# A change to a kernel

A Trainium2 kernel in Tile. Each change is traced through the code before it is run; then its result is given, and at the end why.

## The inputs

From the reference program:

~~~python
D_MODEL = 2048
BATCH = 1
SEQ = 256
DEPTH = 4
CHUNK = 64
Q_BLOCK = 128
N_MIXERS = 3
N_A = (DEPTH + 2) // 3
N_B = (DEPTH + 1) // 3
N_C = DEPTH // 3
PLE_DIM = 256
ROPE_THETA = 10000.0
EPS = 1e-6
DA_HEAD_DIM = 128
DA_V_DIM = 2 * DA_HEAD_DIM
DA_HEADS = D_MODEL // DA_V_DIM
DA_WIDTH = DA_HEADS * DA_V_DIM
MLA_NOPE = 128
MLA_ROPE = 64
MLA_V = 128
MLA_HEADS = D_MODEL // MLA_V
MLA_Q_RANK = 512
MLA_KV_RANK = 512
MLA_WIDTH = MLA_HEADS * MLA_V
LRU_WIDTH = D_MODEL
LRU_BLOCKS = 8
LRU_BLOCK = LRU_WIDTH // LRU_BLOCKS
CONV_WIDTH = 4
LRU_C = 8.0
kernel_name = "hybrid_diffattn_mla_rglru_streaming"
F32 = jnp.float32
~~~

The reference program's inputs, by name, type and shape:

~~~text
x: float32 [1, 256, 2048]
p: float32 [4, 1, 256, 256]
positions: int32 [1, 256]
norm_gain: float32 [4, 2048]
a_w_in: float32 [2, 2048, 8192]
a_q_norm: float32 [2, 128]
a_k_norm: float32 [2, 128]
a_lambda_q1: float32 [2, 128]
a_lambda_k1: float32 [2, 128]
a_lambda_q2: float32 [2, 128]
a_lambda_k2: float32 [2, 128]
a_sub_norm: float32 [2, 256]
a_w_out: float32 [2, 2048, 2048]
b_w_in: float32 [1, 2048, 3136]
b_cq_norm: float32 [1, 512]
b_ckv_norm: float32 [1, 512]
b_w_uq: float32 [1, 512, 3072]
b_w_ukv: float32 [1, 512, 4096]
b_q_nope_norm: float32 [1, 128]
b_q_rope_norm: float32 [1, 64]
b_k_nope_norm: float32 [1, 128]
b_k_rope_norm: float32 [1, 64]
b_w_out: float32 [1, 2048, 2048]
c_w_in: float32 [1, 2048, 4096]
c_conv_w: float32 [1, 4, 2048]
c_conv_b: float32 [1, 2048]
c_w_a: float32 [1, 8, 256, 256]
c_b_a: float32 [1, 2048]
c_w_x: float32 [1, 8, 256, 256]
c_b_x: float32 [1, 2048]
c_lambda: float32 [1, 2048]
c_w_out: float32 [1, 2048, 2048]
ple_norm: float32 [4, 2048]
ple_w_gate: float32 [4, 2048, 2048]
ple_w_proj: float32 [4, 256, 2048]
~~~

## The kernel

This version passes the check below. Parts that the changes do not touch are left out, as marked.

~~~python
import math
from contextlib import ExitStack
import concourse.bass as bass
import concourse.tile as tile
from concourse import mybir
from concourse._compat import with_exitstack
from concourse.masks import make_identity
F32 = mybir.dt.float32
F32R = mybir.dt.float32r
I32 = mybir.dt.int32
AF = mybir.ActivationFunctionType
ALU = mybir.AluOpType
AX = mybir.AxisListType
PSUM = bass.MemoryType.PSUM
D = 2048
NT = 256
DEPTH = 4
KT = D // 128
EPS = 1e-6
NEG = -1e30
MAGIC = 12582912.0
V_NORM = 0
V_PLE = V_NORM + 64
V_CONVW = V_PLE + 64
V_CONVB = V_CONVW + 64
V_BA = V_CONVB + 16
V_BX = V_BA + 16
V_LAM = V_BX + 16
V_CQ = V_LAM + 16
V_CKV = V_CQ + 4
V_QN = V_CKV + 4
V_KN = V_QN + 1
V_INV = V_KN + 1
V_POS = V_INV + 64
V_N = V_POS + 2
def two_pi_parts():
    parts = []
    e = 96
    rest = 497805226624462170461043889244
    for _ in range(5):
        top = rest.bit_length() - 12
        m = rest >> top
        parts.append(float(m) * 2.0 ** (top - e))
        rest -= m << top
    return parts
class Build:
    VERBOSE = False
    RAW = 4
    def __init__(self, ctx, tc, A, out):
        self.tc, self.nc, self.A, self.out = tc, tc.nc, A, out
        pool = lambda name, bufs=1, **kw: ctx.enter_context(tc.tile_pool(name=name, bufs=bufs, **kw))
# ... lines 52 to 54 left out
        self.wk = pool("work")
# ... lines 56 to 58 left out
        self.X = [self.cp.tile([128, KT, 512], F32R, name=f"X{i}") for i in range(2)]
        self.units = []
# ... lines 61 to 71 left out
    def unit(self, src, n, run, need=((), ())):
        self.units.append([src, n, run, need])
    def weave(self, u, n):
        self.woven[u] = n
    def order(self):
        u = 0
        while u < len(self.units):
            n = self.woven.get(u, 1)
            self.seq += [(v, i) for i in range(2) for v in range(u, u + n)]
            u += n
    def dma(self, i, cuts=1, between=None):
        if i < len(self.seq):
            u, j = self.seq[i]
            src, n = self.units[u][0:2]
            h = n // 2
            r = self.raw_p.tile([128, 1024], F32, tag="raw", name="raw")
            for o in range(0, h, h // cuts):
                a = j * h + o
                self.nc.sync.dma_start(out=r[:, o:o + h // cuts], in_=src[:, a:a + h // cuts])
                if between is not None and o == 0:
                    between()
            self.raws[i] = r
    def half(self, i):
        return self.units[self.seq[i][0]][1] // 2
    def prep_hi(self, i, cuts=1):
        if i < len(self.seq):
            h = self.half(i)
            wh = self.w_p.tile([128, 1024], F32R, tag="wh", name="wh")
            for o in range(0, h, h // cuts):
                s = slice(o, o + h // cuts)
                self.nc.scalar.activation(out=wh[:, s], in_=self.raws[i][:, s], func=AF.Copy)
            self.preps[i] = [wh]
    def prep_lo(self, i, cuts=1, between=None):
        if i < len(self.seq):
            h = self.half(i)
            wl = self.w_p.tile([128, 1024], F32R, tag="wl", name="wl")
# ... lines 108 to 117 left out
    def kview(w, n):
        return lambda k: w[:, k * n:(k + 1) * n]
    def spawn(self, gen):
        self.side.append(gen)
    def set(self, name):
        self.flags[name] = self.it
    def ready(self, name):
        return self.flags.get(name, 1 << 30) < self.it
# ... lines 126 to 144 left out
    def run_gens(gens):
        for g in list(gens):
            try:
                next(g)
            except StopIteration:
                gens.remove(g)
# ... lines 151 to 166 left out
    def post(self, fn, need=None):
        self.posts.append((need, fn()))
    def mm(self, out, lhsT, rhs, start, stop):
        self.nc.tensor.matmul(out=out, lhsT=lhsT, rhs=rhs, start=start, stop=stop)
    def bank(self):
        return self.ps_m.tile([128, 512], F32, tag="mm", name="mm")
    def sbank(self):
        return self.ps_s.tile([128, 512], F32, tag="sd", name="sd")
    def small(self, n, tag):
        return self.sm.tile([128, n], F32, tag=tag, name=tag)
    def a_half(self, ps, i, wh, wl, X):
        h, l = self.kview(wh, 128), self.kview(wl, 128)
        for k in range(8):
            x = X[:, 8 * i + k, :]
            if i == 1 and k == 7:
                self.mm(ps[:, 0:256], l(k), x[:, 0:256], False, False)
                self.mm(ps[:, 0:512], h(k), x, False, True)
            else:
                self.mm(ps[:, 0:512], h(k), x, i == 0 and k == 0, False)
                self.mm(ps[:, 0:256], l(k), x[:, 0:256], False, False)
    def a_half_flat(self, ps, i, wh, wl, X):
        h, l = self.kview(wh, 128), self.kview(wl, 128)
        for k in range(8):
            x = X[:, 8 * i + k, :]
            self.mm(ps[:, 0:256], h(k), x[:, 256:512], i == 0 and k == 0, False)
            self.mm(ps[:, 0:256], l(k), x[:, 0:256], False, False)
            self.mm(ps[:, 0:256], h(k), x[:, 0:256], False, i == 1 and k == 7)
    def a_unit(self, src, X, done, need=((), ()), first=None, flat=False):
        st = {}
        def run(i, wh, wl):
            if i == 0:
                if first is not None:
                    first()
                st["ps"] = self.bank()
            (self.a_half_flat if flat else self.a_half)(st["ps"], i, wh, wl, X)
            if i == 1:
                done(st["ps"])
        self.unit(src, 2048, run, need)
    def b_half(self, ps, wh, wl, X, k0, first, last):
        h, l = self.kview(wh, 512), self.kview(wl, 512)
        for k in range(2):
            for tt in range(2):
                xh = X[:, k0 + k, tt * 128:tt * 128 + 128]
                xl = X[:, k0 + k, 256 + tt * 128:256 + tt * 128 + 128]
                self.mm(ps[tt], xl, h(k), first and k == 0, False)
                self.mm(ps[tt], xh, h(k), False, False)
                self.mm(ps[tt], xh, l(k), False, last and k == 1)
    def split(self, X, k, src, gain=None, n=1, e=None):
        nc = self.nc
        if n == 1 and len(src.shape) == 2:
            hi, lo = X[:, k, 0:256], X[:, k, 256:512]
        else:
            hi, lo = X[:, k:k + n, 0:256], X[:, k:k + n, 256:512]
        if gain is None:
            nc.scalar.activation(out=hi, in_=src, func=AF.Copy)
            nc.vector.tensor_tensor(out=lo, in0=src, in1=hi.bitcast(F32), op=ALU.subtract)
        else:
            if e is None:
                nc.scalar.activation(out=hi, in_=src, func=AF.Copy, scale=gain)
            else:
                e.tensor_scalar(out=hi, in0=src, scalar1=gain, scalar2=None, op0=ALU.mult)
            nc.vector.scalar_tensor_tensor(
                out=lo, in0=src, scalar=gain, in1=hi.bitcast(F32), op0=ALU.mult, op1=ALU.subtract)
    def rsqrt(self, y, v):
        self.nc.gpsimd.tensor_tensor(out=y, in0=v, in1=self.nhalf[:, 0:v.shape[1]], op=ALU.pow)
    def acc_sq(self, acc, src, first, e=None):
        nc = self.nc
        if first:
            nc.scalar.activation(out=acc, in_=src, func=AF.Square)
        else:
            t = self.wk.tile([128, 256], F32, tag="sq", name="sq", bufs=2)
            nc.scalar.activation(out=t, in_=src, func=AF.Square)
            (e or nc.gpsimd).tensor_tensor(out=acc, in0=acc, in1=t, op=ALU.add)
    def token_rstd(self, acc, n, key):
        nc = self.nc
        ps = self.sbank()
        for tt in range(2):
            self.mm(ps[:, tt:tt + 1], acc[:, tt * 128:tt * 128 + 128], self.ones[:, 0:1], True, True)
        v, y = (self.small(2, s) for s in ("ncv", "ncy" + key))
        nc.vector.tensor_scalar(out=v, in0=ps[:, 0:2], scalar1=1.0 / n, scalar2=EPS, op0=ALU.mult, op1=ALU.add)
        self.rsqrt(y, v)
        return y
    def norm_rows(self, acc, n, flag):
        nc = self.nc
        y = self.token_rstd(acc, n, "r")
        r = self.wk.tile([128, 256], F32, tag="rstdB", name="rstdB", bufs=2)
        for tt in range(2):
# ... lines 254 to 256 left out
        ps = self.sbank()
# ... lines 258 to 261 left out
    def norm_cols(self, acc, n, key, flag):
        y = self.token_rstd(acc, n, key)
        y2 = self.small(2, "nc2" + key)
        self.nc.gpsimd.tensor_tensor(out=y2, in0=y, in1=y, op=ALU.mult)
        setattr(self, "rs_" + key, (y, y2))
        self.flags[flag] = self.it - 1
        return
        yield
    def setup(self):
        nc, A = self.nc, self.A
        cp = self.cp
        self.hT = cp.tile([128, KT, NT], F32, name="hT")
        self.vec = cp.tile([128, V_N], F32, name="vec")
        self.ident = cp.tile([128, 128], F32, name="ident")
        self.ones = cp.tile([128, 128], F32, name="ones")
        self.cos = cp.tile([128, 2, 64], F32, name="cos")
        self.sin = cp.tile([128, 2, 64], F32, name="sin")
        self.pos_i = self.vec[:, V_POS:V_POS + 2].bitcast(I32)
        self.inv = self.vec[:, V_INV:V_INV + 64]
        self.CS = cp.tile([128, 4, 2, 128], F32, name="CS")
        self.nhalf = cp.tile([128, 16], F32, name="nhalf")
# ... lines 283 to 312 left out
    def warm(self, n):
        ps = self.sbank()
        for _ in range(n):
            self.mm(ps[:, 0:128], self.ones, self.ones, True, True)
    def first_split(self, a, b, e=None):
        for k in range(a, b):
            self.split(self.X[0], k, self.hT[:, k, :], self.vec[:, k:k + 1], e=e)
            self.set(("x", 0, k))
    def first_rest(self):
        for a in (6, 10, 14):
            self.first_split(a, min(a + 4, KT))
            yield
    def load_xt(self):
        i = len(self.xt)
        t = self.wk.tile([128, 1024], F32, tag="ABDD"[i], name="xt", bufs=(1, 1, 2, 2)[i])
        self.nc.sync.dma_start(out=t, in_=self.A["xt"][i])
        self.xt.append(t)
# ... lines 330 to 351 left out
        self.rs_h = (y, y2)
        self.set("rs0")
    def new_acc(self):
        return self.wk.tile([128, 256], F32, tag="acc", name="acc", bufs=2)
    def load_da_rows(self, j):
        self.rows = self.wk.tile([128, 1024], F32, tag="C", name="rows")
        self.nc.sync.dma_start(out=self.rows, in_=self.A["da_rows"][j:j + 1, :].to_broadcast([128, 1024]))
    def trig(self):
        nc = self.nc
        v = nc.vector
        tr = self.wk.tile([128, 5, 128], F32, tag="G", name="trig", bufs=2)
# ... lines 363 to 367 left out
        for tt in range(2):
# ... lines 369 to 392 left out
    def rope_tables(self, idx, gain, half):
        v = self.nc.gpsimd
        st = 64 // half
        C = self.CS[:, 2 * idx, :, 0:2 * half]
        S = self.CS[:, 2 * idx + 1, :, 0:2 * half]
# ... lines 398 to 406 left out
    def rope(self, o, src, idx, tt, nb, half, tmp):
        v = self.nc.vector
        d = 2 * half
        C = self.CS[:, 2 * idx, tt, 0:d].unsqueeze(1).to_broadcast([128, nb, d])
        S = self.CS[:, 2 * idx + 1, tt, 0:d]
        s1 = S[:, 0:half].unsqueeze(1).to_broadcast([128, nb, half])
        s2 = S[:, half:d].unsqueeze(1).to_broadcast([128, nb, half])
        v.tensor_tensor(out=tmp[:, :, 0:half], in0=src[:, :, half:d], in1=s1, op=ALU.mult)
        v.tensor_tensor(out=tmp[:, :, half:d], in0=src[:, :, 0:half], in1=s2, op=ALU.mult)
        v.tensor_tensor(out=o, in0=src, in1=C, op=ALU.mult)
        v.tensor_tensor(out=o, in0=o, in1=tmp, op=ALU.add)
    def da_consts(self, j, layer):
# ... lines 419 to 426 left out
        t = self.wk.tile([128, 2, 128], F32, tag="sq", name="lamt", bufs=2)
# ... lines 428 to 434 left out
        self.sub = self.wk.tile([128, 256], F32, tag="sub", name="sub")
        v.tensor_scalar(out=self.sub, in0=r[:, 768:1024], scalar1=1.0 - lam_init, scalar2=None, op0=ALU.mult)
        self.set(f"dac{layer}")
    def da_layer(self, j, layer, X, Y):
        W = self.A["a_w_in"]
        st = {}
        for hp in range(4):
            for part in "qkvg":
                for c in range(4):
                    g = (hp * 4 + "qkvg".index(part)) * 4 + c
                    def run(i, wh, wl, hp=hp, part=part, c=c):
                        if c == 0 and i == 0:
                            st["ps"] = [self.bank(), self.bank()]
                            if hp == 0 and part == "q":
                                self.spawn(self.da_consts(j, layer))
                        self.b_half(st["ps"], wh, wl, X, 4 * c + 2 * i, c == 0 and i == 0, c == 3 and i == 1)
                        if c == 3 and i == 1:
                            ps = st["ps"]
                            if part == "q":
                                self.keys += 1
                                self.hpst = {"key": self.keys}
                                self.spawn(self.da_attn(layer, hp, self.hpst, Y))
                            f = {"q": self.da_qk, "k": self.da_qk, "v": self.da_v, "g": self.da_g}[part]
                            self.spawn(f(layer, part, self.hpst, ps))
                    need = [[("x", layer, 4 * c + 2 * i + 1)] for i in range(2)] if hp == 0 and part == "q" else ((), ())
                    self.unit(W[j * 64 + g], 2048, run, need)
    def sumsq(self, ps, nb, d, out):
        nc = self.nc
        for tt in range(2):
            t = self.wk.tile([128, nb * d], F32, tag="r0", name="sqt", bufs=2)
            nc.scalar.activation(out=t, in_=ps[tt][:, 0:nb * d], func=AF.Square)
            nc.vector.tensor_reduce(out=out[:, tt * nb:tt * nb + nb], in_=t.rearrange("p (b d) -> p b d", d=d),
                                    axis=AX.X, op=ALU.add)
    def block_inv(self, ss, nb, d, rs, name, mul2=1.0):
        p = self.nc.gpsimd
        rs1, rs2 = (r.unsqueeze(2).to_broadcast([128, 2, nb]) for r in rs)
        w, y = (self.small(2 * nb, s) for s in ("biv", name))
        blocks = lambda x: x.rearrange("p (t b) -> p t b", t=2)
        p.tensor_tensor(out=blocks(w), in0=blocks(ss), in1=rs2, op=ALU.mult)
        p.tensor_scalar(out=w, in0=w, scalar1=1.0 / (d * mul2), scalar2=EPS / mul2, op0=ALU.mult, op1=ALU.add)
        self.rsqrt(y, w)
        p.tensor_tensor(out=blocks(y), in0=blocks(y), in1=rs1, op=ALU.mult)
        return y
    def transposes(self, dst, srcs, scale=None):
        nc = self.nc
        nb = dst.shape[1]
        for b0 in range(0, nb, 2):
# ... lines 482 to 487 left out
            src = ps.rearrange("p (b t) -> p b t", b=2)
            if scale is None:
                nc.scalar.activation(out=o, in_=src, func=AF.Copy)
            else:
                nc.scalar.activation(out=o, in_=src, func=AF.Copy, scale=scale)
    def da_qk(self, layer, part, st, ps):
        nc = self.nc
# ... lines 495 to 498 left out
        idx = 0 if part == "q" else 1
        inv = self.block_inv(ss, 4, 128, self.rs_h, "inv" + part, 2.0 ** -7 if part == "q" else 1.0)
        st["inv" + part] = inv
        rot = self.wk.tile([128, 2, 4, 128], F32, tag="G", name="rot", bufs=2)
        o = [rot[:, 0], rot[:, 1]]
        for tt in range(2):
            tmp = self.wk.tile([128, 4, 128], F32, tag="r3", name="rtmp")
# ... lines 506 to 508 left out
        if part == "k":
            for tt in range(2):
                nc.gpsimd.tensor_tensor(out=o[tt], in0=o[tt], op=ALU.mult,
                                        in1=inv[:, tt * 4:tt * 4 + 4].unsqueeze(2).to_broadcast([128, 4, 128]))
        yield
        yield
        T = self.wk.tile([128, 4, 256], F32, tag="A" if part == "q" else "B", name=part + "T")
        self.transposes(T, [x.rearrange("p b d -> p (b d)") for x in o])
        st[part + "T"] = T
        self.flags[st["key"], part] = self.it
    def da_v(self, layer, part, st, ps):
        V = self.wk.tile([128, 2, 512], F32, tag="C", name="V")
        for tt in range(2):
            self.nc.scalar.activation(out=V[:, tt, :], in_=ps[tt], func=AF.Copy, scale=self.rs_h[0][:, tt:tt + 1])
        st["V"] = V
        self.flags[st["key"], "v"] = self.it
        return
        yield
    def da_g(self, layer, part, st, ps):
        g = self.wk.tile([128, 2, 512], F32, tag="D", name="sg", bufs=2)
        for tt in range(2):
            self.nc.scalar.activation(out=g[:, tt, :], in_=ps[tt], func=AF.Silu, scale=self.rs_h[0][:, tt:tt + 1])
        for tt in range(2):
            x = g[:, tt, :].rearrange("p (h e) -> p h e", h=2)
            self.nc.vector.tensor_tensor(out=x, in0=x, in1=self.sub.unsqueeze(1).to_broadcast([128, 2, 256]),
                                         op=ALU.mult)
        st["g"] = g
        self.flags[st["key"], "g"] = self.it
        return
        yield
    def softmax_part(self, ps, E, nk, blocks, s, nb, scale=None, scales=None):
        nc, v = self.nc, self.nc.vector
        n = len(blocks)
        P = ps[:, 0:n * nk].rearrange("p (b k) -> p b k", k=nk)
        v.memset(P[0:64, :, nk - 64:nk], NEG)
# ... lines 544 to 546 left out
        if scales is None:
            v.tensor_scalar(out=nb_, in0=mx, scalar1=-scale, scalar2=None, op0=ALU.mult)
        else:
            v.scalar_tensor_tensor(out=nb_, in0=mx, scalar=-1.0, in1=scales, op0=ALU.mult, op1=ALU.mult)
        for i, b in enumerate(blocks):
            nc.scalar.activation(out=E[:, b, 0:nk], in_=P[:, i, :], func=AF.Exp, bias=nb_[:, i:i + 1],
                                 scale=scale if scales is None else scales[:, i:i + 1], accum_out=s[:, b:b + 1])
    def da_attn(self, layer, hp, st, Y):
        nc, v = self.nc, self.nc.vector
# ... lines 556 to 560 left out
        E0 = self.wk.tile([128, 4, 128], F32, tag="E0", name="E0")
        E1 = self.wk.tile([128, 4, 256], F32, tag="E1", name="E1")
        ps = self.sbank()
        for b in range(4):
            self.mm(ps[:, b * 128:b * 128 + 128], qT[:, b, 0:128], kT[:, b, 0:128], True, True)
        self.softmax_part(ps, E0, 128, range(4), s[:, 0:4], 0, scales=inv[:, 0:4])
        yield
        for b0 in (0, 2):
            ps = self.sbank()
            for b in (0, 1):
                self.mm(ps[:, b * 256:b * 256 + 256], qT[:, b0 + b, 128:256], kT[:, b0 + b, :], True, True)
            self.softmax_part(ps, E1, 256, (b0, b0 + 1), s[:, 4:8], 0, scales=inv[:, 4 + b0:6 + b0])
            yield
        rec = self.small(8, "srec")
        v.reciprocal(out=rec, in_=s)
        cc = self.small(4, "cc")
        sv = s.rearrange("p (a c) -> p a c", c=2)
        rv = rec.rearrange("p (a c) -> p a c", c=2)
        v.scalar_tensor_tensor(out=cc, in0=sv[:, :, 0], scalar=self.nlam, in1=rv[:, :, 1], op0=ALU.mult, op1=ALU.mult)
        for j in range(2):
            for tt, E in ((0, E0), (1, E1)):
                v.scalar_tensor_tensor(out=E[:, 2 * j, :], in0=E[:, 2 * j + 1, :], scalar=cc[:, 2 * tt + j:2 * tt + j + 1],
                                       in1=E[:, 2 * j, :], op0=ALU.mult, op1=ALU.add)
        yield
        WT = self.wk.tile([128, 2, 384], F32, tag="P", name="WT")
        for j in range(2):
            ps = self.sbank()
            nc.tensor.transpose(ps[:, 0:128], E0[:, 2 * j, :], self.ident)
            nc.tensor.transpose(ps[:, 128:256], E1[:, 2 * j, 0:128], self.ident)
            nc.tensor.transpose(ps[:, 256:384], E1[:, 2 * j, 128:256], self.ident)
            nc.scalar.activation(out=WT[:, j, :], in_=ps[:, 0:384], func=AF.Copy)
        yield
        while not self.ready((key, "v")):
            yield
        V = st["V"]
        o = [self.sbank(), self.sbank()]
        so = self.small(4, "so")
        for j in range(2):
            e = slice(j * 256, j * 256 + 256)
            self.mm(o[0][:, e], WT[:, j, 0:128], V[:, 0, e], True, True)
        for j in range(2):
            e = slice(j * 256, j * 256 + 256)
            self.mm(o[1][:, e], WT[:, j, 128:256], V[:, 0, e], True, False)
            self.mm(o[1][:, e], WT[:, j, 256:384], V[:, 1, e], False, True)
        for tt in range(2):
            for j in range(2):
                t = self.wk.tile([128, 256], F32, tag="sq", name="osq", bufs=2)
                nc.scalar.activation(out=t, in_=o[tt][:, j * 256:j * 256 + 256], func=AF.Square,
                                     accum_out=so[:, 2 * tt + j:2 * tt + j + 1])
        w, y = (self.small(4, n) for n in ("ow", "oy"))
        r0 = rv[:, :, 0]
        g_ = nc.gpsimd
        g_.tensor_tensor(out=w, in0=so, in1=r0, op=ALU.mult)
        g_.tensor_tensor(out=w, in0=w, in1=r0, op=ALU.mult)
        g_.tensor_scalar(out=w, in0=w, scalar1=1.0 / 256, scalar2=EPS, op0=ALU.mult, op1=ALU.add)
        self.rsqrt(y, w)
        g_.tensor_tensor(out=y, in0=y, in1=r0, op=ALU.mult)
        yield
        while not self.ready((key, "g")):
            yield
        g = st["g"]
        for tt in range(2):
            for j in range(2):
                e = slice(j * 256, j * 256 + 256)
                v.scalar_tensor_tensor(out=g[:, tt, e], in0=o[tt][:, e], scalar=y[:, 2 * tt + j:2 * tt + j + 1],
                                       in1=g[:, tt, e], op0=ALU.mult, op1=ALU.mult)
        yield
        for f0 in (0, 2):
            ps = self.sbank()
            for f in range(2):
                for tt in range(2):
                    nc.tensor.transpose(ps[:, f * 256 + tt * 128:f * 256 + tt * 128 + 128],
                                        g[:, tt, (f0 + f) * 128:(f0 + f + 1) * 128], self.ident)
            self.split(Y, 4 * hp + f0, ps.rearrange("p (f t) -> p f t", f=2), n=2)
        self.set(("y", layer, hp))
    def mla_layer(self, layer, X, Y):
        A = self.A
        nc, v = self.nc, self.nc.vector
        XC = Y[:, 8:16, :]
        ms = {}
        def a_unit(src, fn, flag, need=((), ()), first=None):
            self.a_unit(src, X, lambda ps: self.post(lambda: fn(ps), flag), need, first)
        def lat(m):
            def fn(ps):
                c = self.fold(ps, "cl")
                v.tensor_tensor(out=c, in0=c, in1=self.rstdB, op=ALU.mult)
                yield
                if m < 8:
                    col = V_CQ + m
                    self.split(XC, m, c, self.vec[:, col:col + 1])
                    self.set(("xc", m))
                    key = "q" if m < 4 else "kv"
                    if m % 4 == 0:
                        ms["acc" + key] = self.new_acc()
                    self.acc_sq(ms["acc" + key], c, m % 4 == 0)
                    if m % 4 == 3:
                        self.pre.append(self.norm_cols(ms["acc" + key], 512, "c" + key, "rsc" + key))
                else:
                    self.spawn(self.mla_kpe(c))
            return fn
        def gate(m):
            def fn(ps):
                if m % 4 == 0:
                    ms["sg"] = self.wk.tile([128, 4, 256], F32, tag="D", name="sgT", bufs=2)
                    ms["sgs", m // 4] = ms["sg"]
                c = self.fold(ps, "cl")
                v.tensor_tensor(out=c, in0=c, in1=self.rstdB, op=ALU.mult)
                sg = ms["sg"]
                yield
                nc.scalar.activation(out=sg[:, m % 4, :], in_=c, func=AF.Silu)
                if m % 4 == 3:
                    self.set(("sg", m // 4))
# ... lines 673 to 677 left out
        def proj(src, k0, fn):
            st = {}
            def run(i, wh, wl):
                if i == 0:
                    st["ps"] = [self.bank(), self.bank()]
                self.b_half(st["ps"], wh, wl, XC, k0 + 2 * i, i == 0, i == 1)
                if i == 1:
                    self.spawn(fn(st["ps"]))
            self.unit(src, 2048, run, [[("xc", k0 + 3)], ()])
        def hg(i):
            def start(ps):
                self.spawn(self.mla_attn(i, ms, Y))
                return self.mla_nope(ps, i, "q", ms)
            proj(A["b_uq"][[0, 2, 3, 5][i]], 0, start)
            if i % 2 == 0:
                proj(A["b_uq"][[1, 0, 4][i]], 0, lambda ps: self.mla_pe(ps, i, ms))
            proj(A["b_ukv"][2 * i], 4, lambda ps: self.mla_nope(ps, i, "k", ms))
            proj(A["b_ukv"][2 * i + 1], 4, lambda ps: self.mla_v(ps, i, ms))
        def gates(r):
            for m in r:
                a_unit(A["b_gate"][m], gate(m), f"rs{layer}")
# ... lines 699 to 707 left out
    def fold(self, ps, tag):
        c = self.wk.tile([128, 256], F32, tag=tag, name=tag, bufs=2)
        self.nc.scalar.activation(out=c, in_=ps[:, 256:512], func=AF.Copy)
        self.nc.vector.tensor_tensor(out=c, in0=ps[:, 0:256], in1=c, op=ALU.add)
        return c
    def mla_consts(self):
        nc, v = self.nc, self.nc.vector
        self.qkg = self.small(1, "qkg")
        v.tensor_tensor(out=self.qkg, in0=self.vec[:, V_QN:V_QN + 1], in1=self.vec[:, V_KN:V_KN + 1], op=ALU.mult)
        r = self.wk.tile([128, 128], F32, tag="sub", name="mrows")
        nc.gpsimd.dma_start(out=r, in_=self.A["mla_rows"].to_broadcast([128, 128]))
        yield
        yield
        self.rope_tables(0, r[:, 0:64], 32)
        self.rope_tables(1, r[:, 64:128], 32)
        self.set("mlac")
    def mla_kpe(self, c):
        nc, v = self.nc, self.nc.vector
        yield
        ps = self.sbank()
        for tt in range(2):
            nc.tensor.transpose(ps[:, tt * 128:tt * 128 + 128], c[:, tt * 128:tt * 128 + 128], self.ident)
        src = ps[:, 0:256].rearrange("p (t d) -> p t d", t=2)[:, :, 0:64]
        kp3 = self.wk.tile([128, 3, 2, 64], F32, tag="E0", name="kp3")
# ... lines 732 to 738 left out
        z = self.wk.tile([128, 2, 2, 128], F32, tag="r3", name="kpz")
# ... lines 740 to 742 left out
        for tt in range(2):
# ... lines 744 to 750 left out
        ps = self.sbank()
# ... lines 752 to 755 left out
        self.kpeT = self.wk.tile([128, 2, NT], F32, tag="xp", name="kpeT")
        nc.scalar.activation(out=self.kpeT.rearrange("p e t -> p (e t)"), in_=ps, func=AF.Copy)
        self.set("kpe")
    def mla_nope(self, ps, i, part, ms):
# ... lines 760 to 767 left out
        x = self.wk.tile([128, 2, 512], F32, tag="G", name="nope", bufs=2)
        for tt in range(2):
            nc.scalar.activation(out=x[:, tt, :], in_=ps[tt], func=AF.Copy)
        yield
        for tt in range(2):
# ... lines 773 to 776 left out
        T = self.wk.tile([128, 4, 256], F32, tag="A" if part == "q" else "B", name=part + "nT")
# ... lines 778 to 780 left out
    def mla_pe(self, ps, i, ms):
# ... lines 782 to 787 left out
        rot = self.wk.tile([128, 2, 8, 64], F32, tag="G", name="prot", bufs=2)
        o = [rot[:, 0], rot[:, 1]]
        for tt in range(2):
            nc.scalar.activation(out=o[tt], in_=ps[tt].rearrange("p (b d) -> p b d", d=64), func=AF.Copy)
        for tt in range(2):
            yield
            tmp = self.wk.tile([128, 8, 64], F32, tag="r3", name="ptmp")
# ... lines 795 to 798 left out
        T = self.wk.tile([128, 4, 256], F32, tag="H", name="peT")
# ... lines 800 to 803 left out
    def mla_v(self, ps, i, ms):
        while not self.ready("rsckv"):
            yield
        V = self.wk.tile([128, 2, 512], F32, tag="C", name="mV")
        for tt in range(2):
            self.nc.scalar.activation(out=V[:, tt, :], in_=ps[tt], func=AF.Copy, scale=self.rs_ckv[0][:, tt:tt + 1])
        ms["v", i] = V
        self.set(("v", i))
    def mla_attn(self, i, ms, Y):
        nc, v = self.nc, self.nc.vector
        scale = 192.0 ** -0.5
# ... lines 815 to 819 left out
        E0 = self.wk.tile([128, 4, 128], F32, tag="E0", name="mE0")
        E1 = self.wk.tile([128, 4, 256], F32, tag="E1", name="mE1")
        def scores1(h0):
            ps = self.sbank()
            for h in (h0, h0 + 1):
                o = ps[:, (h - h0) * 256:(h - h0) * 256 + 256]
                self.mm(o, qT[:, h, 128:256], kT[:, h, :], True, False)
                self.mm(o, pT[:, ph + h // 2, 128:256], kp[:, h % 2, :], False, True)
            self.softmax_part(ps, E1, 256, (h0, h0 + 1), s[:, 4:8], 0, scale=scale)
        rec = self.small(8, "srec")
        def normalise(h0):
            for tt, E in ((0, E0), (1, E1)):
                c = slice(tt * 4 + h0, tt * 4 + h0 + 2)
                v.reciprocal(out=rec[:, c], in_=s[:, c])
                for h in (h0, h0 + 1):
                    v.tensor_scalar(out=E[:, h, :], in0=E[:, h, :], scalar1=rec[:, tt * 4 + h:tt * 4 + h + 1],
                                    scalar2=None, op0=ALU.mult)
        PT = self.wk.tile([128, 4, 384], F32, tag="P", name="PT")
        def transpose_p(h0):
            for h in (h0, h0 + 1):
                ps = self.sbank()
                nc.tensor.transpose(ps[:, 0:128], E0[:, h, :], self.ident)
                nc.tensor.transpose(ps[:, 128:256], E1[:, h, 0:128], self.ident)
                nc.tensor.transpose(ps[:, 256:384], E1[:, h, 128:256], self.ident)
                nc.scalar.activation(out=PT[:, h, :], in_=ps[:, 0:384], func=AF.Copy)
        ps = self.sbank()
# ... lines 846 to 862 left out
        V, sg = ms["v", i], ms["sgs", i]
# ... lines 864 to 874 left out
    def lru_layer(self, layer, X, Y, tags):
        A = self.A
        nc, v = self.nc, self.nc.vector
        ls = {}
        def a_unit(src, fn, need=((), ()), first=None):
            self.a_unit(src, X, lambda ps: self.post(lambda: fn(ps), f"rs{layer}"), need, first)
        def xb(m):
            def fn(ps):
                i = m % 4
                if i == 0:
                    ls["xc"] = self.wk.tile([128, 4, 256], F32, tag="A" if (m // 4) % 2 else "B", name="xc")
                    ls["XC"] = [self.wk.tile([128, 2, 512], F32R, tag=t, name="XC") for t in "HP"]
                if m % 2 == 0:
                    ls["xp"] = self.wk.tile([128, 2, 260], F32, tag="xp", name="xp")
                xp = ls["xp"][:, m % 2, :]
                t = self.wk.tile([128, 256], F32, tag="cl", name="xt", bufs=2)
                v.memset(xp[:, 0:3], 0.0)
                nc.scalar.activation(out=t, in_=ps[:, 256:512], func=AF.Copy)
                v.tensor_tensor(out=t, in0=ps[:, 0:256], in1=t, op=ALU.add)
                v.tensor_tensor(out=xp[:, 3:259], in0=t, in1=self.rstdB, op=ALU.mult)
                xc, XC = ls["xc"][:, i, :], ls["XC"]
                yield
                cw = V_CONVW + 4 * m
                nc.scalar.activation(out=xc, in_=xp[:, 3:259], func=AF.Identity, scale=self.vec[:, cw + 3:cw + 4],
                                     bias=self.vec[:, V_CONVB + m:V_CONVB + m + 1])
                for jj in (2, 1, 0):
                    v.scalar_tensor_tensor(out=xc, in0=xp[:, jj:jj + 256], scalar=self.vec[:, cw + jj:cw + jj + 1],
                                           in1=xc, op0=ALU.mult, op1=ALU.add)
                yield
                self.split(XC[i // 2], i % 2, xc)
                self.set(("XC", m))
            return fn
        def gate(m):
            def fn(ps):
                if m % 4 == 0:
                    ls["z", m // 4] = self.wk.tile([128, 4, 256], F32, tag="C" if m < 12 else "G", name="z",
                                                       bufs=1 if m < 12 else 2)
                c = self.fold(ps, "cl")
                v.tensor_tensor(out=ls["z", m // 4][:, m % 4, :], in0=c, in1=self.rstdB, op=ALU.mult)
                self.set(("z", m))
                return
                yield
            return fn
        def ax(P):
            banks = {}
            def run(g, wh, wl):
                h, l = (x.rearrange("p (a k n) -> p a k n", a=2, k=2) for x in (wh, wl))
                XC = ls["XC"]
                for a in range(2):
                    ps = banks[g, a] = self.sbank()
                    for jt in range(2):
                        o = ps[:, jt * 256:jt * 256 + 256]
                        c = slice(jt * 128, jt * 128 + 128)
                        for k in range(2):
                            X2 = XC[g][:, k, :]
                            self.mm(o, h[:, a, k, c], X2[:, 0:256], k == 0, False)
                            self.mm(o, h[:, a, k, c], X2[:, 256:512], False, False)
                            self.mm(o, l[:, a, k, c], X2[:, 0:256], False, k == 1)
                if g == 0:
                    return
                xc = ls["xc"]
                def fn():
                    ri = [self.wk.tile([128, 4, 256], F32, tag="E1" if a == 0 else "D", name="ri", bufs=1 if a == 0 else 2) for a in range(2)]
                    for (g, a), ps in sorted(banks.items(), key=lambda b: b[0][1]):
                        if (g, a) == (0, 1):
                            yield
                        for jt in range(2):
                            m = 4 * P + 2 * g + jt
                            col = (V_BA if a == 0 else V_BX) + m
                            nc.scalar.activation(out=ri[a][:, 2 * g + jt, :], in_=ps[:, jt * 256:jt * 256 + 256],
                                                 func=AF.Sigmoid, bias=self.vec[:, col:col + 1])
                    self.spawn(self.lru_scan(P, ri[0], ri[1], xc, ls, Y))
                self.post(fn)
            self.unit(A["c_ax"][P], 2048, run, [[("XC", 4 * P + 3)], ()])
        self.weave(len(self.units), 3)
        for P in range(4):
            n0 = (0, 0, 0, 0)[P]
            n1 = (2, 2, 2, 2)[P]
            for m in range(4 * P, 4 * P + n0):
                a_unit(A["c_gate"][m], gate(m))
            for m in range(4 * P, 4 * P + 4):
                need = [[("x", layer, 7)], [("x", layer, 15)]] if m < 3 else ((), ())
                a_unit(A["c_xb"][m], xb(m), need, (lambda: self.spawn(self.lru_consts())) if m == 0 else None)
            for m in range(4 * P + n0, 4 * P + n1):
                a_unit(A["c_gate"][m], gate(m))
# ... lines 960 to 965 left out
    def lru_consts(self):
# ... lines 967 to 971 left out
        nc.vector.tensor_tensor(out=z, in0=n, in1=lam, op=ALU.max)
        nc.scalar.activation(out=z, in_=z, func=AF.Exp, scale=-1.0)
        v.tensor_scalar(out=t, in0=z, scalar1=2.0, scalar2=None, op0=ALU.add)
        nc.vector.reciprocal(out=t, in_=t)
# ... lines 976 to 988 left out
    def lru_scan(self, P, r, ig, xc, ls, Y):
        nc, v = self.nc, self.nc.vector
        a = self.wk.tile([128, 4, 256], F32, tag="G", name="a", bufs=2)
        for i in range(4):
            m = 4 * P + i
            nc.scalar.activation(out=a[:, i, :], in_=r[:, i, :], func=AF.Exp, scale=self.c8n[:, m:m + 1])
        for i in range(4):
            m = 4 * P + i
            nc.scalar.activation(out=r[:, i, :], in_=r[:, i, :], func=AF.Tanh, scale=self.c8p[:, m:m + 1])
        nc.gpsimd.tensor_tensor(out=ig, in0=ig, in1=xc, op=ALU.mult)
        b = xc
        v.tensor_tensor(out=b, in0=a, in1=a, op=ALU.mult)
        yield
        v.scalar_tensor_tensor(out=b, in0=b, scalar=1.0, in1=r, op0=ALU.add, op1=ALU.mult)
        nc.scalar.activation(out=b, in_=b, func=AF.Sqrt)
        yield
        v.tensor_tensor(out=b, in0=b, in1=ig, op=ALU.mult)
        for i in range(4):
            v.tensor_tensor_scan(out=r[:, i, :], data0=a[:, i, :], data1=b[:, i, :], initial=0.0,
                                 op0=ALU.mult, op1=ALU.add)
        z = None
        for a, b in ((0, 4),) if P < 3 else ((0, 3), (3, 4)):
            while not self.ready(("z", 4 * P + b - 1)):
                yield
            z = ls["z", P][:, a:b, :]
            nc.scalar.activation(out=z, in_=z, func=AF.Silu)
            if P < 3:
                yield
            v.tensor_tensor(out=z, in0=z, in1=r[:, a:b, :], op=ALU.mult)
            if P < 3 or a == 0:
                yield
            self.split(Y, 4 * P + a, z, n=b - a)
        self.set(("y", 2, P))
    def ple_proj(self, layer, i, tag, bufs):
        nc = self.nc
        held = []
        def run(j, h, l):
            held.append((h, l))
            if j == 0:
                return
            (wh, wl) = zip(*held)
            if i == 0:
                self.pw = [None] * 4
            banks = []
            for b in range(2):
                ps = self.bank()
                banks.append(ps)
                for e in range(2):
                    o = ps[:, e * 256:e * 256 + 256]
                    c = slice((2 * b + e) * 128, (2 * b + e + 1) * 128)
                    for k in range(2):
                        self.mm(o, wh[k][:, c], self.XP[:, k, 0:256], k == 0, False)
                        self.mm(o, wh[k][:, c], self.XP[:, k, 256:512], False, False)
                        self.mm(o, wl[k][:, c], self.XP[:, k, 0:256], False, k == 1)
            def fn():
                pw = self.pw[i] = self.wk.tile([128, 4, 256], F32, tag=tag, name="pw", bufs=bufs)
                for b in range(2):
                    nc.scalar.activation(out=pw[:, 2 * b:2 * b + 2, :].rearrange("p a t -> p (a t)"),
                                         in_=banks[b], func=AF.Copy)
                self.set(("pw", layer, i))
                return
                yield
            self.post(fn)
        self.unit(self.A["ple_w_proj"][4 * layer + i], 1024, run, [(), [("xp", layer)]])
    def load_p(self, layer, tag, bufs, wait):
        pr = self.wk.tile([128, 2, 256], F32, tag="r3", name="praw")
        self.nc.sync.dma_start(out=pr, in_=self.A["p"][layer])
        for _ in range(wait):
            yield
        self.XP = self.wk.tile([128, 2, 512], F32R, tag=tag, name="XP", bufs=bufs)
        for k in range(2):
            self.split(self.XP, k, pr[:, k, :])
        self.set(("xp", layer))
    def out_proj(self, layer, W, Y, X, mid):
        nc, v = self.nc, self.nc.vector
        st = {}
        if layer % 3 == 2:
            self.weave(len(self.units), 3)
        for m in range(KT):
            def done(ps, m=m):
                def fn():
                    if m == 0:
                        st["acc"] = self.new_acc()
                    hk = self.hT[:, m, :]
                    v.tensor_tensor(out=hk, in0=ps[:, 0:256], in1=hk, op=ALU.add)
                    v.tensor_tensor(out=hk, in0=ps[:, 256:512], in1=hk, op=ALU.add)
                    yield
                    col = V_PLE + 16 * layer + m
                    self.split(X, m, hk, self.vec[:, col:col + 1])
                    self.acc_sq(st["acc"], hk, m == 0)
                    self.set(("h", layer, m))
                    if m == KT - 1:
                        self.pre.append(self.norm_rows(st["acc"], D, f"ple{layer}"))
                self.post(fn)
            self.a_unit(W[m], Y, done, [[("y", layer, i) for i in r] for r in ((0, 1), (2, 3))])
            if m in mid:
                self.ple_proj(layer, *mid[m])
    def ple(self, layer, X, Xn):
        nc, v = self.nc, self.nc.vector
        st = {}
        self.weave(len(self.units), 3)
        for m in range(KT):
            flat = layer == DEPTH - 1 and m == KT - 1
            def done(ps, m=m, flat=flat):
                def fn():
                    if m == 0:
                        st["acc"] = self.new_acc()
                    hk = self.hT[:, m, :]
                    last = m == KT - 1
                    if flat:
                        c = self.wk.tile([128, 256], F32, tag="cl", name="cl", bufs=2)
                        v.tensor_tensor(out=c, in0=ps[:, 0:256], in1=self.rstdB, op=ALU.mult)
                    else:
                        c = self.fold(ps, "cl")
                        v.tensor_tensor(out=c, in0=c, in1=self.rstdB, op=ALU.mult)
                    if not last:
                        yield
                    nc.scalar.activation(out=c, in_=c, func=AF.Sigmoid)
                    p = v if last else nc.gpsimd
                    p.tensor_tensor(out=c, in0=c, in1=self.pw[m // 4][:, m % 4, :], op=ALU.mult)
                    p.tensor_tensor(out=hk, in0=hk, in1=c, op=ALU.add)
                    if not last:
                        yield
                    if layer == DEPTH - 1:
                        nc.sync.dma_start(out=self.out[:, m, :], in_=hk)
                        return
                    if m < KT - 2:
                        yield
                    col = V_NORM + 16 * (layer + 1) + m
                    self.split(Xn, m, hk, self.vec[:, col:col + 1])
                    self.set(("x", layer + 1, m))
                    self.acc_sq(st["acc"], hk, m == 0, v if last else None)
                    if last:
                        if (layer + 1) % 3 == 0:
                            self.pre.append(self.norm_cols(st["acc"], D, "h", f"rs{layer + 1}"))
                        else:
                            self.pre.append(self.norm_rows(st["acc"], D, f"rs{layer + 1}"))
                self.post(fn, f"ple{layer}")
            need = [[("h", layer, 7)], [("h", layer, 15), ("pw", layer, 3)]] if m < 3 else ((), ())
            self.a_unit(self.A["ple_w_gate"][layer * KT + m], X, done, need, flat=flat)
    def at_first(self, u0, fn):
        run0 = self.units[u0][2]
        def run(i, wh, wl):
            if i == 0:
                fn()
            run0(i, wh, wl)
        self.units[u0][2] = run
    def build(self):
        A = self.A
        x, y = self.X
        nA = 0
        for layer in range(DEPTH):
            u0 = len(self.units)
            kind = layer % 3
            tags = {0: [("A", 1), ("B", 1), ("G", 2), ("G", 2)], 1: [("A", 1), ("B", 1), ("G", 2), ("E1", 1)],
                    2: [("B", 1), ("C", 1), ("D", 2), ("A", 1)]}[kind]
            if kind == 0:
                self.da_layer(nA, layer, x, y)
                W = A["a_w_out"][nA * KT:(nA + 1) * KT]
                if layer > 0:
                    self.at_first(u0, lambda nA=nA: self.load_da_rows(nA))
                nA += 1
            elif kind == 1:
                self.mla_layer(layer, x, y)
                W = A["b_w_out"]
            else:
                self.lru_layer(layer, x, y, tags)
                W = A["c_w_out"]
            u1 = len(self.units) - (4, 4, 6)[kind]
            xp = (("H", 1, 2), ("G", 2, 2), ("H", 1, 1))[kind]
            if kind < 2:
                for i in range(4):
                    self.ple_proj(layer, i, *tags[i])
            self.out_proj(layer, W, y, x, {3: (3, *tags[3])} if kind == 2 else {})
            self.at_first(u1, lambda layer=layer, xp=xp: self.spawn(self.load_p(layer, *xp)))
            self.ple(layer, x, y)
            x, y = y, x
        self.order()
        with self.tc.manual_schedule():
# ... lines 1168 to 1171 left out
def trunk_kernel(ctx: ExitStack, tc: tile.TileContext, A, out):
    Build(ctx, tc, A, out).build()
def _stat(w):
    import numpy as np
    k, m = w.shape
    return np.ascontiguousarray(w.reshape(k // 128, 128, m // 128, 128).transpose(2, 1, 0, 3)).reshape(m // 128, 128, k)
def _mov(w):
    import numpy as np
    k, m = w.shape
    return np.ascontiguousarray(
        w.reshape(k // 512, 4, 128, m // 512, 512).transpose(3, 0, 2, 1, 4)).reshape(m // 512, k // 512, 128, 2048)
def _cols(v):
    import numpy as np
    return np.ascontiguousarray(v.reshape(-1, 128).T)
# ... lines 1186 to 1233 left out
def kernel(**inputs):
# ... lines 1235 to 1239 left out
    A = {n: nc.dram_tensor(f"in_{n}", v.shape, mybir.dt.from_np(v.dtype), kind="ExternalInput").ap()
         for n, v in arrays.items()}
    out = nc.dram_tensor("out_0", (128, KT, NT), F32, kind="ExternalOutput").ap()
# ... lines 1243 to 1248 left out
~~~

## The check

Each version is built for the chip and then run in the instruction-level simulator with its race detector on. The run must end, and the outputs must be finite and agree with the reference within bounds. A version can fail by a data race, a semaphore race, a deadlock, NaN or inf, wrong values, a read of memory that it has not written, or a refusal by the build. The simulator fills memory that was never written with NaN and refuses most reads of bytes that still belong to an earlier tile. Tile gives a tile its slot at its first write; tiles of one tag take their slots in the order in which the code first writes them, while other ready work may be reordered; a deadlock over slots is found when the kernel is built.

## Change 1, to the kernel above

~~~diff
--- before.py
+++ after.py
@@ -517,9 +517,12 @@
         st[part + "T"] = T
         self.flags[st["key"], part] = self.it
     def da_v(self, layer, part, st, ps):
-        V = self.wk.tile([128, 2, 512], F32, tag="C", name="V")
-        for tt in range(2):
-            self.nc.scalar.activation(out=V[:, tt, :], in_=ps[tt], func=AF.Copy, scale=self.rs_h[0][:, tt:tt + 1])
+        V = [self.wk.tile([128, 2, 512], F32R, tag=t, name="V") for t in "CH"]
+        for tt in range(2):
+            r = self.rs_h[0][:, tt:tt + 1]
+            self.nc.scalar.activation(out=V[0][:, tt, :], in_=ps[tt], func=AF.Copy, scale=r)
+            self.nc.vector.scalar_tensor_tensor(out=V[1][:, tt, :], in0=ps[tt], scalar=r, in1=V[0][:, tt, :].bitcast(F32),
+                                                op0=ALU.mult, op1=ALU.subtract)
         st["V"] = V
         self.flags[st["key"], "v"] = self.it
         return
@@ -582,26 +585,28 @@
                 v.scalar_tensor_tensor(out=E[:, 2 * j, :], in0=E[:, 2 * j + 1, :], scalar=cc[:, 2 * tt + j:2 * tt + j + 1],
                                        in1=E[:, 2 * j, :], op0=ALU.mult, op1=ALU.add)
         yield
-        WT = self.wk.tile([128, 2, 384], F32, tag="P", name="WT")
+        WT = self.wk.tile([128, 2, 2, 384], F32R, tag="P", name="WT")
         for j in range(2):
             ps = self.sbank()
             nc.tensor.transpose(ps[:, 0:128], E0[:, 2 * j, :], self.ident)
             nc.tensor.transpose(ps[:, 128:256], E1[:, 2 * j, 0:128], self.ident)
             nc.tensor.transpose(ps[:, 256:384], E1[:, 2 * j, 128:256], self.ident)
-            nc.scalar.activation(out=WT[:, j, :], in_=ps[:, 0:384], func=AF.Copy)
+            nc.scalar.activation(out=WT[:, j, 0, :], in_=ps[:, 0:384], func=AF.Copy)
+            v.tensor_tensor(out=WT[:, j, 1, :], in0=ps[:, 0:384], in1=WT[:, j, 0, :].bitcast(F32), op=ALU.subtract)
         yield
         while not self.ready((key, "v")):
             yield
         V = st["V"]
         o = [self.sbank(), self.sbank()]
         so = self.small(4, "so")
-        for j in range(2):
-            e = slice(j * 256, j * 256 + 256)
-            self.mm(o[0][:, e], WT[:, j, 0:128], V[:, 0, e], True, True)
-        for j in range(2):
-            e = slice(j * 256, j * 256 + 256)
-            self.mm(o[1][:, e], WT[:, j, 128:256], V[:, 0, e], True, False)
-            self.mm(o[1][:, e], WT[:, j, 256:384], V[:, 1, e], False, True)
+        for tt, ks in ((0, (0,)), (1, (0, 1))):
+            for j in range(2):
+                e = slice(j * 256, j * 256 + 256)
+                for k in ks:
+                    q = slice((tt + k) * 128, (tt + k + 1) * 128)
+                    self.mm(o[tt][:, e], WT[:, j, 0, q], V[1][:, k, e], k == 0, False)
+                    self.mm(o[tt][:, e], WT[:, j, 1, q], V[0][:, k, e], False, False)
+                    self.mm(o[tt][:, e], WT[:, j, 0, q], V[0][:, k, e], False, k == ks[-1])
         for tt in range(2):
             for j in range(2):
                 t = self.wk.tile([128, 256], F32, tag="sq", name="osq", bufs=2)
@@ -943,7 +948,11 @@
                             col = (V_BA if a == 0 else V_BX) + m
                             nc.scalar.activation(out=ri[a][:, 2 * g + jt, :], in_=ps[:, jt * 256:jt * 256 + 256],
                                                  func=AF.Sigmoid, bias=self.vec[:, col:col + 1])
-                    self.spawn(self.lru_scan(P, ri[0], ri[1], xc, ls, Y))
+                    scan = self.lru_scan(P, ri[0], ri[1], xc, ls, Y)
+                    if P < 3:
+                        self.spawn(scan)
+                    else:
+                        yield from scan
                 self.post(fn)
             self.unit(A["c_ax"][P], 2048, run, [[("XC", 4 * P + 3)], ()])
         self.weave(len(self.units), 3)
@@ -1037,9 +1046,9 @@
                     o = ps[:, e * 256:e * 256 + 256]
                     c = slice((2 * b + e) * 128, (2 * b + e + 1) * 128)
                     for k in range(2):
-                        self.mm(o, wh[k][:, c], self.XP[:, k, 0:256], k == 0, False)
-                        self.mm(o, wh[k][:, c], self.XP[:, k, 256:512], False, False)
-                        self.mm(o, wl[k][:, c], self.XP[:, k, 0:256], False, k == 1)
+                        self.mm(o, wh[k][:, c], self.XP[k][:, 0:256], k == 0, False)
+                        self.mm(o, wh[k][:, c], self.XP[k][:, 256:512], False, False)
+                        self.mm(o, wl[k][:, c], self.XP[k][:, 0:256], False, k == 1)
             def fn():
                 pw = self.pw[i] = self.wk.tile([128, 4, 256], F32, tag=tag, name="pw", bufs=bufs)
                 for b in range(2):
@@ -1055,9 +1064,15 @@
         self.nc.sync.dma_start(out=pr, in_=self.A["p"][layer])
         for _ in range(wait):
             yield
-        self.XP = self.wk.tile([128, 2, 512], F32R, tag=tag, name="XP", bufs=bufs)
+        if tag == "r0":
+            XP = [self.wk.tile([128, 1, 512], F32R, tag=tag, name="XP", bufs=bufs) for _ in range(2)]
+            XP = [x[:, 0, :] for x in XP]
+        else:
+            XP = self.wk.tile([128, 2, 512], F32R, tag=tag, name="XP", bufs=bufs)
+            XP = [XP[:, k, :] for k in range(2)]
+        self.XP = XP
         for k in range(2):
-            self.split(self.XP, k, pr[:, k, :])
+            self.split(XP[k].unsqueeze(1), 0, pr[:, k, :])
         self.set(("xp", layer))
     def out_proj(self, layer, W, Y, X, mid):
         nc, v = self.nc, self.nc.vector
@@ -1146,7 +1161,7 @@
                 self.da_layer(nA, layer, x, y)
                 W = A["a_w_out"][nA * KT:(nA + 1) * KT]
                 if layer > 0:
-                    self.at_first(u0, lambda nA=nA: self.load_da_rows(nA))
+                    self.at_first(u0 - 4, lambda nA=nA: self.load_da_rows(nA))
                 nA += 1
             elif kind == 1:
                 self.mla_layer(layer, x, y)
@@ -1154,8 +1169,8 @@
             else:
                 self.lru_layer(layer, x, y, tags)
                 W = A["c_w_out"]
-            u1 = len(self.units) - (4, 4, 6)[kind]
-            xp = (("H", 1, 2), ("G", 2, 2), ("H", 1, 1))[kind]
+            u1 = len(self.units) - (4, 4, 10)[kind]
+            xp = (("H", 1, 2), ("G", 2, 2), ("r0", 2, 2))[kind]
             if kind < 2:
                 for i in range(4):
                     self.ple_proj(layer, i, *tags[i])
~~~

### Trace

1. The hunks, in order.
   - `da_v`: one F32 tile V (tag C) becomes two F32R tiles (tags C and H). It adds a VectorE read of `ps[tt]`.
   - `da_attn`: WT becomes `[128,2,2,384]` F32R in tag P, with an added VectorE subtract. PV becomes three matmuls per product.
   - `ax`: for P = 3 the scan runs inside the post.
   - `ple_proj`: XP is indexed as a list of two APs.
   - `load_p`: a branch for tag `r0` makes two `[128,1,512]` tiles.
   - `build`: `load_da_rows` moves to `u0 - 4`. The LRU's `u1` goes from 6 to 10 units back, and its XP moves from `("H",1,1)` to `("r0",2,2)`.

2. Space.
   - A V tile is 2*512*4 = 4096 B. Tag H already holds `peT`, 4*256*4 = 4096 B, and `XC`, also 4096 B.
   - WT is now 2*2*384*4 = 6144 B. Tag P already holds `PT`, 4*384*4 = 6144 B.
   - An `r0` tile is 512*4 = 2048 B, and `sqt` with nb*d = 512 is 2048 B with `bufs=2`.
   - No slot grows.

3. Operands of `da_v`. ScalarE reads `ps[tt]` in PSUM and writes V[0] in SBUF. VectorE then computes `ps*r - V[0]`. It has one PSUM tensor, one SBUF tensor and a `[128,1]` pointer scalar, so it stays within the limit of one PSUM tensor input that the Trainium skill's PSUM page gives. Could both engines touch the same bank at once? The VectorE instruction reads `V[0][:, tt, :]`, which the ScalarE read of that bank produces, so it follows that instruction. While VectorE handles bank tt = 0, ScalarE may handle tt = 1, a different `bank()` tile. No collision results.

4. WT. The three transposes fill `ps[:, 0:384]`, then ScalarE writes `WT[:, j, 0, :]`, and VectorE subtracts it into `WT[:, j, 1, :]`. The same data dependency orders the two readers. The `hi.bitcast(F32)` form is the one in `split`. Every element of both halves is written for j = 0 and 1, so the matmuls read nothing unwritten.

5. PV indices.
   - tt = 0: `ks=(0,)`, q = 0:128, V row block 0. WT 0:128 holds E0 transposed.
   - tt = 1, k = 0: q = 128:256, from E1 keys 0:128, with V block 0.
   - tt = 1, k = 1: q = 256:384, keys 128:256, with V block 1.
   
   The sum is Whi*Vlo + Wlo*Vhi + Whi*Vhi. Only the Wlo*Vlo term is missing, as in `b_half`. Values agree to the precision that the projections already use.

6. Accumulation flags. For `o[1]`, j = 0 the flags are start on k = 0's first matmul, five more without start, and stop on the last. Then j = 1 starts in the same bank, and its `first_mm` clears the bits of the whole 2 KiB bank. Does that spoil j = 0? Its group has already received all six matmuls, and the clear removes bits, not data. For `o[0]` each group has three matmuls and stop comes at `k == ks[-1] = 0`. Both are sound.

7. Tag C and H rotation between head pairs. V[0] and V[1] of pair hp+1 are written after pair hp's PV, one part-cycle later. A pair spans 4 parts * 4 units * 2 halves = 32 halves. V[1] has the same writer and reader as V[0], so H adds no constraint beyond C between pairs.

8. Tag H against XP in a DA layer. Here is a new conflict: `xp` for kind 0 is still `("H", 1, 2)`, and H has one slot. The last V[1] must have had its PV matmuls emitted before XP's first write, or that write waits for readers placed behind it.
   - Number pair 3's halves: q 0-7, k 8-15, v 16-23, g 24-31.
   - `u1 = len - 4` is the unit g, c = 0, so `load_p` is spawned at half 24. It issues the DMA, yields twice, and then writes XP.
   - `da_v` is spawned at half 23, so V[1] is written before XP and its flag is ready about half 24.
   - `da_qk` for k is spawned at half 15. The printed part has two yields before the transposes. The left-out lines hold the rest, plausibly two or three more, which puts kT near 19 or 20.
   - `da_attn` then needs one step for E0, two for E1, one for `cc` and one for WT. PV falls in the sixth step, near 25 or 26.
   
   In `side`, `da_attn` was appended at half 7, ahead of `load_p`. `run_gens` walks the list in order, so in the same half PV is emitted before XP. On this estimate the margin is thin, and the deciding yields in `da_qk` and the body of `step` are left out. Nothing printed shows XP ahead of PV, so the suspicion remains but is not established.

9. XP after V[1] if order holds. XP's ScalarE and VectorE writes wait on PE matmuls that need only WT and V, both written earlier in program order. No cycle forms.

10. `ax` for P = 3. `yield from scan` keeps the generator in the posts. The scan waits on `("z", 14)` and `("z", 15)`, set by gate posts that may come later. Would a waiting post block them? Existing post generators already yield in mid-course (`xb` twice), so they are resumed after their first `next`. `run_gens` calls `next` on each entry of a list without stopping at one that yields. How `step` moves posts into such a list is left out. The post's own need is None, so a head-of-list need test would not be what holds it. The scan's own code and operands are unchanged, and it can only start sooner.

11. Slots for that scan. Tag G (two slots) sees `a` of P = 2, `z` of P = 3 and `a` of P = 3. The third needs `a` of P = 2 free, which is read up to scan 2's `tensor_tensor_scan`. That lies before ax(3) unless the left-out unit order differs. `pw` 3 in tag A follows out_proj m = 3, after scan 3 has used `xc` through its `tensor_tensor_scan`; `("y",2,3)` gates the second half of the output projection.

12. `load_p` with `r0`. Both tiles take separate slots: k = 0 is written first, k = 1 second, and `bufs=2`. `x[:, 0, :]` gives `[128,512]`, and `unsqueeze(1)` gives `[128,1,512]`. In `split` with n = 1 and a two-dimensional src, `X[:, 0, 0:256]` and `X[:, 0, 256:512]` are in bounds. The matmuls read `self.XP[k][:, 0:256]` and `256:512`, all written. The printed LRU code never uses `r0`. Layer 3's `sumsq` uses it only after `ple_proj` 3, placed at out_proj m = 3, has read XP. The earlier `u1` makes `("xp", 2)` set sooner, which cannot starve the `ple_proj` need. `praw` in `r3` may meet `lru_consts`, which is left out but is spawned at m = 0, far ahead.

13. `load_da_rows` at `u0 - 4`. This is ple layer 2, m = 12. The last tag C tile is `pw` 1, read by m = 4 to 7. Post m = 7 is created at the end of unit 7, about half 15, and has one yield before its `pw` read. Unit 12 begins at half 24. So the reads precede the DMA in program order, and the DMA waits for the slot. The next C tile, V[0] of layer 3, comes after `da_consts` as before. `self.rows` has no other reader in between.

14. Weighing. Values, flags, space and operand rules close. The riskiest new access is XP's write into tag H against the PV reads of V[1] in pair 3. A failure there would be a slot deadlock. List order in `run_gens` and the two yields in `load_p` favour the safe order. The second risk is the P = 3 scan within the posts. The forecast is a pass, with a deadlock as the main alternative.

Verdict before the run: it passes the check (chance of passing: 75 in 100).

### Result

The version deadlocked.

~~~text
DeadlockException: Deadlock detected!
Tile raw_3290 (needed by I-3291, InstDMACopy from kernel.py::90) is waiting for a slot of tag 'raw' (without tag= or offset=, a tile's tag is its name) of pool 'raw' (bufs=4); all of that tag's slots are held by raw_3195, raw_3225, raw_3241, raw_3271.
Tile XP_3283 (needed by I-3284, InstActivation from kernel.py::221) is waiting for a slot of tag 'H' of pool 'work' (bufs=1); all of that tag's slots are held by V_3138.
If the tiles on a line above must be live at the same time, raise bufs= for their tag or give some of them another tag.
  line 1258, in kernel: with tile.TileContext(nc) as tc:
~~~

## Trying a fix

Step 8 suspected this fault: `XP_3283` asks for tag H's only slot while `V_3138`, the new low half of V, still has its PV matmuls behind that write. `raw_3290` queues up behind. XP needs slots that V does not use; tag `r0` keeps its timing.

~~~diff
--- before.py
+++ after.py
@@ -1171,5 +1171,5 @@
                 W = A["c_w_out"]
             u1 = len(self.units) - (4, 4, 10)[kind]
-            xp = (("H", 1, 2), ("G", 2, 2), ("r0", 2, 2))[kind]
+            xp = (("r0", 2, 2), ("G", 2, 2), ("r0", 2, 2))[kind]
             if kind < 2:
                 for i in range(4):
~~~

In a DA layer the printed users of `r0` are the `sqt` tiles of `sumsq`, last written for pair 3's k part, well before XP. Both 2048-byte slots fit, and `load_p` already has the branch. XP then never waits for V. No total grows and the wait stays 2. What remains at risk is a left-out use of `r0`, or a later deadlock in layer 2 or 3 that this one hid, such as the P = 3 scan. Chance of passing: 77 in 100.

The patched version passed the check.

The pass confirms that `XP` on tag `H` was the fault; that `raw_3290` only queued behind it is a likely reading. The patch cures it for the check; the patched version was not run on a chip. The change keeps all its parts, while `XP` now shares two slots with the `sqt` tiles. That `sumsq` last writes them for pair 3's k part rests on left-out lines of `da_qk`. No hunk was tested alone.

## Why change 1 failed

With one slot, a new tile's first write waits for every read of the old tile, so those reads may not depend on work behind that write. The rule comes from Tile's handling of tags. Before the change V was one tile in tag `C`, and no printed tile of a kind 0 layer besides XP used `H`, which protected the same `("H", 1, 2)`.

On a chip. The build stops while the instructions are being ordered, so no program exists and nothing reaches a chip.

The trace in hindsight. Step 8 found the right pair and then let it go. It set PV "near 25 or 26" by calling the yields of `da_qk` "plausibly two or three more", and gave PV the tie over `load_p` through list order. The build refutes that estimate, since the tile on `H` still held its slot at XP's write, and step 14's sentence that list order and the two yields "favour the safe order" falls with it. That estimate carried the verdict. The printed code already showed the danger: `V[1]`'s readers stand behind several yields and a `ready` test of `da_attn`, and XP is written after only two yields with no test that PV had been traced. Step 9 tested only the case "if order holds" and did not follow the opposite case.

Step 7's "H adds no constraint beyond C between pairs" holds between pairs. The two tags differ at the end of the layer, where XP takes `H` and nothing printed takes `C` that early: `pw` uses A, B and G. The branch for tag `r0` that step 12 had checked for layer 2 also served the patched version here.

To carry over. When a change puts a new tile into a tag, list the tiles of that tag in the order of their first writes, across layers too, and check that each tile's last reader is traced before the first write of the tile that takes its slot. A flag or an exact count of the yields can show this. A margin estimated from yields that are not in view leaves the deadlock open.
